# A change to a kernel

A Trainium2 kernel in raw Bass. Each change is traced through the code before it is run; then its result is given, and at the end why.

## The inputs

From the reference program:

~~~python
D_MODEL = 1024
BATCH = 1
SEQ = 512
DEPTH = 2
N_MIXERS = 2
N_GLA = (DEPTH + 1) // 2
N_POOL = DEPTH // 2
EPS = 1e-6
D_FF = 2816
GLA_HEADS = 4
GLA_KD = D_MODEL // 2
GLA_VD = D_MODEL
GLA_DK = GLA_KD // GLA_HEADS
GLA_DV = GLA_VD // GLA_HEADS
GATE_RANK = 16
GATE_TAU = 16.0
CHUNK = 64
POOL_WINDOWS = (2, 4, 8, 16)
POOL_GROUPS = len(POOL_WINDOWS)
POOL_GC = D_MODEL // POOL_GROUPS
MEM_LEN = 256
X_HEADS = 4
X_DH = D_MODEL // X_HEADS
kernel_name = "hybrid_gla_pool_macaron_memxattn"
_drawn_inputs = setup_inputs
def setup_inputs(seed: int = 0) -> dict:
    key = jax.random.key(seed)
    ks = iter(jax.random.split(key, 40))
    def nrm(shape, fan_in):
        return jax.random.normal(next(ks), shape, jnp.float32) * (fan_in ** -0.5)
    def gain(shape):
        return 1.0 + 0.02 * jax.random.normal(next(ks), shape, jnp.float32)
    def small(shape):
        return 0.01 * jax.random.normal(next(ks), shape, jnp.float32)
    D = D_MODEL
    return {
        "x": jax.random.normal(next(ks), (BATCH, SEQ, D), jnp.float32),
        "mem": jax.random.normal(next(ks), (BATCH, MEM_LEN, D), jnp.float32),
        "n_ffn1": gain((DEPTH, D)),
        "ffn1_w_gu": nrm((DEPTH, D, 2 * D_FF), D),
        "ffn1_w_down": nrm((DEPTH, D_FF, D), D_FF),
        "n_mix": gain((DEPTH, D)),
        "gla_w_in": nrm((N_GLA, D, 2 * GLA_KD + 2 * GLA_VD), D),
        "gla_w_g1": nrm((N_GLA, D, GATE_RANK), D),
        "gla_w_g2": nrm((N_GLA, GATE_RANK, GLA_KD), GATE_RANK),
        "gla_b_g": small((N_GLA, GLA_KD)),
        "gla_onorm": gain((N_GLA, GLA_DV)),
        "gla_w_out": nrm((N_GLA, GLA_VD, D), GLA_VD),
        "pool_w": nrm((N_POOL, POOL_GROUPS, POOL_GC, POOL_GC), POOL_GC),
        "pool_b": small((N_POOL, POOL_GROUPS, POOL_GC)),
        "pool_scale": gain((N_POOL, D)),
        "n_xattn": gain((DEPTH, D)),
        "n_mem": gain((DEPTH, D)),
        "x_w_q": nrm((DEPTH, D, D), D),
        "x_w_kv": nrm((DEPTH, D, 2 * D), D),
        "x_w_o": nrm((DEPTH, D, D), D),
        "n_ffn2": gain((DEPTH, D)),
        "ffn2_w_gu": nrm((DEPTH, D, 2 * D_FF), D),
        "ffn2_w_down": nrm((DEPTH, D_FF, D), D_FF),
        "n_final": gain((D,)),
    }
def setup_inputs(seed=0):
    import zlib
    import numpy as np
    out = dict(_drawn_inputs(seed))
    spreads = {}
    factors = {'n_ffn1': 4.032,
     'gla_b_g': 8.0,
     'gla_onorm': 5.109,
     'pool_b': 8.0,
     'pool_scale': 19.359,
     'n_xattn': 8.0,
     'n_mem': 8.0,
     'n_ffn2': 6.351,
     'n_final': 8.442}
    for name, (base, spread) in spreads.items():
        noise = np.random.default_rng([zlib.crc32(name.encode()), seed]).standard_normal(out[name].shape)
        drawn = base * np.exp(spread * noise) if base else spread * noise
        out[name] = __import__('jax').numpy.asarray(drawn.astype(out[name].dtype))
    for name, factor in factors.items():
        out[name] = (out[name] * factor).astype(out[name].dtype)
    return out
~~~

## The kernel

This version passes the check below. Parts that the changes do not touch are left out, as marked.

~~~python
from collections import namedtuple
from contextlib import ExitStack
import concourse.bass as bass
from concourse import mybir
F32 = mybir.dt.float32
F32R = mybir.dt.float32r
I32 = mybir.dt.int32
ALU = mybir.AluOpType
ACT = mybir.ActivationFunctionType
AX_X = mybir.AxisListType.X
P = 128
KB = 1024
def trunk(nc, io, out):
    _, SEQ, D = io.x.shape
    MEM = io.mem.shape[1]
    D_FF = io.ffn1_w_down.shape[1]
    T = SEQ // P
    C = D // P
# ... lines 19 to 23 left out
    TAU = 16.0
# ... lines 25 to 32 left out
    COLS = 256
    assert (SEQ, D, DK, DV, MT, FC) == (512, 1024, P, 2 * P, 2, 22)
    at, slot_end, slot_rows = {}, [], []
    Place = namedtuple("Place", "slot part out")
    placed = {"parts": 0, "outs": 0}
    def place(name, parts, outs, rows=0):
        at[name] = Place(len(slot_end), placed["parts"], placed["outs"])
        placed["parts"] += parts
        placed["outs"] += outs
        if rows:
            slot_end.append(placed["parts"])
            slot_rows.append(rows)
# ... lines 45 to 75 left out
    def place_rest():
        place_ffn(1)
        place_ffn(2)
        place_cross_keys(1)
        for h in range(4):
            place(("xv", 1, h), 2, 2, C)
        place("pool", 8, 8, C)
# ... lines 83 to 89 stand in the diff
    SLOTS = len(slot_end)
    OUTS = placed["outs"]
    LAST = 8
    H_BASE = {0: 0, 1: 8, 2: 16, 3: 24, 4: 32, 6: 40, 7: 48}
    ctx = ExitStack()
    with ctx:
        def sb(name, shape, dt=F32):
            return ctx.enter_context(nc.sbuf_tensor(name, shape, dt))
        def sem(name):
            return ctx.enter_context(nc.semaphore(name))
        x = sb("x", [P, C, SEQ])
        h_hi, h_lo = sb("h_hi", [P, C, SEQ], F32R), sb("h_lo", [P, C, SEQ], F32R)
        raw = sb("raw", [P, 2, C, COLS])
        w_hi, w_lo = sb("w_hi", [P, 2, C, COLS], F32R), sb("w_lo", [P, 2, C, COLS], F32R)
        rms = sb("rms", [P, SEQ])
        rms_tok = sb("rms_tok", [P, T])
        acc = sb("acc", [P, SEQ])
        t = sb("t", [P, 2, SEQ])
        sq = sb("sq", [P, 2, SEQ])
        ident, mask = sb("ident", [P, P]), sb("mask", [P, P])
        mean_d, mean_dv = sb("mean_d", [P, P]), sb("mean_dv", [P, 1])
        eps, idle = sb("eps", [P, 1]), sb("idle", [P, 1])
# ... lines 112 to 124 left out
        NR = sum(r.shape[0] for r in rows)
        cols = sb("cols", [P, NR])
        def col(name, c):
            return cols[:, at_row[name] + c:at_row[name] + c + 1]
        def gain(f, c):
# ... lines 130 to 135 stand in the diff
                    e.enter_context(nc.sbuf_tensor(f"below_{name}", [P, offset // 4], F32))
                return e.enter_context(nc.sbuf_tensor(name, shape, dt))
        x_tok = region("x_tok", 0, [P, T, D])
        vec_rows = region("vec_rows", 88 * KB, [P, P])
        first_rows = region("first_rows", 89 * KB, [P, P])
# ... lines 141 to 147 left out
        S = region("S", 52 * KB, [P, 2, DV])
# ... lines 149 to 181 left out
        y_tok = region("y_tok", 0, [P, T, D])
        ps = ctx.enter_context(nc.psum_tensor("ps", [P, 8, 512], F32))
        names = """first_loaded first_cols_done vec_loaded gates_loaded identity_ready consts_ready mask_ready
# ... lines 185 to 192 left out
                mem_loaded mem_squared mem_root mem_rms_ready mem_scaled mem_transposed m_hi_ready
                m_lo_ready xk_hi_ready xv_hi_ready xq_hi_ready scores_done max_ready neg_max_ready exp_done
                sum_inverted p_ready p_transposed pT_hi_ready pT_lo_ready xo_hi_ready
# ... lines 196 to 220 stand in the diff
            return nc.tensor.matmul(out_ap, left[1], right[0], start=False, stop=last)
        @block.sync
        def _(sp):
            def load_x(g):
                sp.dma_start(x_tok[:, :, g * COLS:(g + 1) * COLS],
                             io.x[0].rearrange("(t p) d -> p t d", p=P)[:, :, g * COLS:(g + 1) * COLS])\
                  .then_inc(x_loaded[g], 16)
            def load(w, split_before, nrows, src):
                if split_before is not None:
                    sp.wait_ge(sig.w_lo_ready, split_before)
                sp.dma_start(raw[:, w % 2, 0:nrows, :], src).then_inc(raw_loaded[w % 2], 16)
            def columns(weight, first_row, nrows, first_col):
                view = weight.rearrange("(k p) n -> p k n", p=P)
                return view[:, first_row:first_row + nrows, bass.ds(first_col, COLS)]
            def load_fixed(name, weight, first_row, nrows, first_col):
                w = at[name].slot
                load(w, w - 1 if w >= 2 else None, nrows, columns(weight, first_row, nrows, first_col))
            def load_ffn(n):
                layer = n // 2
                gu, down = ((io.ffn1_w_gu, io.ffn1_w_down), (io.ffn2_w_gu, io.ffn2_w_down))[n % 2]
# ... lines 241 to 249 stand in the diff
                    load(w0, w0 - 1 + 2 * j, C, columns(gu[layer], 0, C, j * COLS))
                    load(w0 + 1, w0 + 2 * j, C, columns(gu[layer], 0, C, j * COLS + D_FF))
                w0 = at[("down", n, 0, 0)].slot
                with sp.Fori(0, 2) as i:
# ... lines 254 to 264 left out
            def load_cross(i):
                for pair in range(4):
                    load_fixed(("xq", i, pair), io.x_w_q[i], 0, C, pair * COLS)
                if i == 0:
# ... lines 269 to 276 stand in the diff
                    load_fixed(name, io.gla_w_out[0], 0, 4, name[2] * COLS)
                elif name[0] != "c":
                    first = {"Q": 0, "K": D // 2, "V": D, "R": 2 * D}[name[0]]
                    load_fixed(name, io.gla_w_in[0], 0, C, first + int(name[1]) * COLS)
# ... lines 281 to 286 left out
            load_cross_keys(1)
            load_cross_values(1)
            w = at["pool"].slot
# ... lines 290 to 298 stand in the diff
        @block.gpsimd
        def _(pool):
            nc.gpsimd.memset(ident[:], 0.0).then_inc(sig.consts_ready, 1)
            nc.gpsimd.memset(mask[:], 1.0).then_inc(sig.consts_ready, 1)
            nc.gpsimd.memset(mean_d[:], 1.0 / D).then_inc(sig.consts_ready, 1)
            nc.gpsimd.memset(mean_dv[:], 1.0 / DV).then_inc(sig.consts_ready, 1)
            nc.gpsimd.memset(eps[:], EPS).then_inc(sig.consts_ready, 1)
            pool.wait_ge(sig.consts_ready, 5)
            nc.gpsimd.affine_select(out=ident[:], in_=ident[:], compare_op=ALU.not_equal, fill=1.0, base=0,
                                    pattern=[[-1, P]], channel_multiplier=1).then_inc(sig.identity_ready, 1)
# ... lines 309 to 313 left out
            def pool_last_groups():
                nc.gpsimd.memset(sums_last[:, :, :, 0:PAD], 0.0).then_inc(sig.last_window, 1)
                pool.wait_ge(sig.last_window, 1)
                pool.wait_ge(sig.norm_ready, RMS_FEEDS.index(5) + 1)
# ... lines 318 to 320 left out
                for g in (2, 3):
# ... lines 322 to 338 left out
                    nc.gpsimd.tensor_tensor(src[:, :, body], src[:, :, body],
                                            inv_count[:, g, PAD - 1:PAD].unsqueeze(1).broadcast_to([P, 2, SEQ - PAD]),
                                            ALU.mult).then_inc(sig.last_window, 1)
                    windows += 3
                    pool.wait_ge(sig.last_window, windows)
# ... lines 344 to 361 stand in the diff
                row += vec.shape[0]
            add_squares(1)
# ... lines 364 to 370 stand in the diff
              .then_inc(sig.scanmask_ready, 1)
            pool.wait_ge(sig.qin_ready, HEADS)
            pool.wait_ge(sig.decay_ready, HEADS)
# ... lines 374 to 376 left out
            pool.wait_ge(sig.part_done, at[("gu", 1, 0)].part)
# ... lines 378 to 384 left out
        def _(pe):
            def chunk_bank(o):
                if o >= 4:
                    pe.wait_ge(sig.evacuated, o - 3)
                return o % 4
            def weights(s, kk, c):
                cs = slice(c * P, (c + 1) * P)
                return w_hi[:, s, kk, cs], w_lo[:, s, kk, cs]
            def project(name, right, nrows=C, k0=0, feed=None, n=SEQ, middle=None, new=None):
                w = at[name].slot
                pe.wait_ge(sig.w_lo_ready, w + 1)
                if feed is not None:
                    banks = [chunk_bank(at[name].out + c) for c in range(2)]
                    for kk in range(nrows):
                        pe.wait_ge(sig.h_ready, H_BASE[feed] + kk + 1)
                        for c in range(2):
                            last = three_products(ps[:, banks[c], :], weights(w % 2, kk, c),
                                                  (right[0][:, kk, :], right[1][:, kk, :]), kk == 0, kk == nrows - 1)
                            if kk == nrows - 1:
                                last.then_inc(sig.part_done, 1)
                    norm(feed)
                    return
                for c in range(2):
                    bank = chunk_bank(at[name].out + c)
                    for kk in range(nrows):
                        if new is not None and c == 0:
                            pe.wait_ge(new[0], new[1] + kk + 1)
                        last = three_products(ps[:, bank, 0:n], weights(w % 2, kk, c),
                                              (right[0][:, k0 + kk, 0:n], right[1][:, k0 + kk, 0:n]),
                                              kk == 0, kk == nrows - 1)
                    last.then_inc(sig.part_done, 1)
                    if middle is not None and c == 0:
                        middle()
            def project_rows(name, left, tiles, middle=None):
                w = at[name].slot
                pe.wait_ge(sig.w_lo_ready, w + 1)
                for tt in range(tiles):
                    bank = chunk_bank(at[name].out + tt)
                    ts = slice(tt * P, (tt + 1) * P)
                    for kk in range(C):
                        last = three_products(ps[:, bank, 0:COLS], (left[0][:, kk, ts], left[1][:, kk, ts]),
                                              (w_hi[:, w % 2, kk, :], w_lo[:, w % 2, kk, :]), kk == 0, kk == C - 1)
                    last.then_inc(sig.part_done, 1)
# ... lines 428 to 434 stand in the diff
                    last = nc.tensor.matmul(ps[:, 4, :], mean_d[:], acc[:], start=True, stop=True)
                if f in TOK_FEEDS:
# ... lines 437 to 442 stand in the diff
                for tt in range(T):
                    last = nc.tensor.matmul(ps[:, 4, tt * P:(tt + 1) * P], rms_tok[:, tt:tt + 1].broadcast_to([P, P]),
                                            ident[:], start=True, stop=True)
                last.then_inc(sig.rms_spread, 1)
# ... lines 447 to 456 stand in the diff
                        pe.wait_ge(sig.w_lo_ready, w0 + s + 1 + 2 * j)
                        for c in range(2):
                            o = o0 + 2 * s + c
                            pe.wait_ge(sig.evacuated, o - 3 + 4 * j)
# ... lines 461 to 463 left out
                            last.then_inc(sig.part_done, 1)
# ... lines 465 to 467 left out
                with pe.Fori(0, 2) as i:
                    for pair in range(2):
                        for g, (k0, nrows) in enumerate(GROUPS):
                            s = 3 * pair + g
                            pe.wait_ge(sig.w_lo_ready, w0 + s + 1 + 6 * i)
                            pe.wait_ge(sig.mid_ready, FC * n + k0 + nrows)
                            for c in range(2):
                                o = o0 + 2 * pair + c
                                if g == 0:
                                    pe.wait_ge(sig.evacuated, o - 3 + 4 * i)
                                for kk in range(nrows):
                                    last = three_products(ps[:, o % 4, :], weights((w0 + s) % 2, kk, c),
# ... lines 480 to 498 stand in the diff
                    pe.wait_ge(sig.z_biased, HEADS)
                else:
                    pe.wait_ge(sig.s_ready, 7 * h)
                for tt in range(T):
                    ts = slice(tt * P, (tt + 1) * P)
                    nc.tensor.transpose(ps[:, 4, ts], k[:, h % 2, ts], ident[:])
                pe.wait_ge(sig.qk_lo_ready, h + 1)
                for tt in range(T):
                    ts = slice(tt * P, (tt + 1) * P)
# ... lines 508 to 510 left out
            def gla_updates(h):
                pe.wait_ge(sig.kst_lo_ready, h + 1)
                pe.wait_ge(sig.at_ready, h + 1)
                pe.wait_ge(sig.evacuated, at[f"V{h}"].out + T)
                for n in UPDATE_ORDER:
                    if n == UPDATE_ORDER[-1] and h > 0:
                        pe.wait_ge(sig.o_scaled, 2 * h)
                    tt, half = n // 2, n % 2
# ... lines 519 to 523 left out
            def gla_outputs(h):
                pe.wait_ge(sig.at_lo_ready, h + 1)
                pe.wait_ge(sig.qin_lo_ready, h + 1)
                for c in range(2):
                    bank = chunk_bank(at[f"c{h}"].out + c)
                    vs = slice(c * P, (c + 1) * P)
                    for tt in range(T):
                        ts = slice(tt * P, (tt + 1) * P)
# ... lines 532 to 573 left out
            def scores(i, h):
# ... lines 575 to 583 left out
                for tt in range(T):
                    ts = slice(tt * P, (tt + 1) * P)
# ... lines 586 to 614 left out
            def cross(i):
                hh = (h_hi, h_lo)
# ... lines 617 to 649 left out
            def project_cross_out(i, pair):
                name = ("xo", i, pair)
                w = at[name].slot
                pe.wait_ge(sig.w_lo_ready, w + 1)
                for c in range(2):
                    bank = chunk_bank(at[name].out + c)
                    for kk in range(C):
                        if pair == 0 and c == 0 and kk % 2 == 0:
                            pe.wait_ge(sig.evacuated, at[("pv", i, kk // 2)].out + 2)
                        last = three_products(ps[:, bank, :], weights(w % 2, kk, c), (xo_hi[:, kk, :], xo_lo[:, kk, :]),
                                              kk == 0, kk == C - 1)
                    last.then_inc(sig.part_done, 1)
            ffn(0, between=transpose_vectors)
            hh, oo = (h_hi, h_lo), (o_hi, o_lo)
            project("Q0", hh, feed=1)
            pe.wait_ge(sig.g_lo_ready, 1)
            for kk in range(C):
                last = three_products(ps[0:RANK, 6, :], (g1_hi[:, kk, :], g1_lo[:, kk, :]),
                                      (h_hi[:, kk, :], h_lo[:, kk, :]), kk == 0, kk == C - 1)
            last.then_inc(sig.g1_done, 1)
            spread_rms(1)
            project("K0", hh)
# ... lines 672 to 678 stand in the diff
                    .then_inc(sig.z_done, 1)
            project_rows("V0", hh, T)
            project("R0", hh)
# ... lines 682 to 727 left out
            pe.wait_ge(sig.w_lo_ready, w + 1)
            for g in range(4):
                pe.wait_ge(sig.p_lo_ready, g + 1)
                for c in range(2):
# ... lines 732 to 736 left out
                    last.then_inc(sig.part_done, 1)
            cross(1)
            ffn(3)
            for piece in range(2 * T):
                tile, half = piece % T, piece // T
# ... lines 742 to 748 stand in the diff
                    m = 4 * half + c
                    if tile == 0:
                        pe.wait_ge(sig.y_ready, m + 1)
                    last = nc.tensor.transpose(ps[:, OUT_BANK[piece], c * P:(c + 1) * P],
# ... lines 753 to 755 left out
        def _(act):
            def hi_part(out_ap, in_ap, **kw):
                return nc.scalar.activation(out_ap, in_ap, ACT.Copy, **kw)
            def split_hi(s, loaded, done, nrows):
                act.wait_ge(raw_loaded[s], loaded)
                if done is not None:
                    act.wait_ge(sig.part_done, done)
                hi_part(w_hi[:, s, 0:nrows, :], raw[:, s, 0:nrows, :]).then_inc(sig.w_hi_ready, 1)
            def split_next(w):
                if w + 2 < SLOTS:
                    split_hi(w % 2, 16 * ((w + 2) // 2 + 1), slot_end[w], slot_rows[w + 2])
            def feed(f, m):
# ... lines 768 to 778 stand in the diff
                    nc.scalar.activation(rms_tok[:], ps[:, 5, 0:T], ACT.Sqrt, bias=eps[:]).then_inc(sig.tok_root, 1)
# ... lines 780 to 786 stand in the diff
                    for c in range(2):
                        act.wait_ge(sig.evacuated, o0 + c + 1 + 4 * j)
                        nc.scalar.activation(t[:, c, :], t[:, c, :], ACT.Silu).then_inc(sig.silu_done, 1)
                    split_hi(w0 % 2, j * 16 + 16 * ((w0 + 2) // 2 + 1), p0 + 2 + 4 * j, C)
                    for c in range(2):
                        act.wait_ge(sig.evacuated, o0 + c + 3 + 4 * j)
                        hi_part(mid_hi[:, 2 * j + c, :], t[:, c, :]).then_inc(sig.mid_hi_ready, 1)
# ... lines 794 to 799 stand in the diff
                            for m in (2 * pair, 2 * pair + 1):
                                feed(FEED_AFTER[n], m)
                        split_next(at[("down", n, pair, g)].slot)
            def part(name, c):
                act.wait_ge(sig.part_done, at[name].part + c + 1)
                return (at[name].out + c) % 4
# ... lines 806 to 809 left out
            def gates_ln():
                for pair, z in enumerate((u, gate[1])):
                    act.wait_ge(sig.gate_exp, pair + 1)
                    nc.scalar.activation(z[:], z[:], ACT.Ln, bias=1.0).then_inc(sig.gate_ln, 1)
            def decayed_qk(h, meanwhile=None):
# ... lines 815 to 817 left out
                nc.scalar.activation(e[:, 1, :], e[:, 0, :], ACT.Exp, scale=-1.0 / TAU).then_inc(sig.exp_ready, 1)
                nc.scalar.activation(e[:, 0, :], e[:, 0, :], ACT.Exp, scale=1.0 / TAU).then_inc(sig.exp_ready, 1)
# ... lines 820 to 830 left out
            def entering_q(h):
# ... lines 832 to 834 left out
                nc.scalar.activation(decay[:], b[:, h, :].rearrange("p (n c) -> p n c", c=CH)[:, :, CH - 1], ACT.Exp,
                                     scale=1.0 / TAU).then_inc(sig.decay_ready, 1)
# ... lines 837 to 865 left out
            def memory_scale(i):
                act.wait_ge(sig.mem_loaded, 16 * (i + 1))
                junk = (e, t)[i]
                for mt in range(MT):
                    if mt:
                        act.wait_ge(sig.mem_squared, MT * i + mt)
                    nc.scalar.activation(junk[:].rearrange("p a b -> p (a b)"), mem_tok[i][:, mt, :], ACT.Square,
                                         scale=float(D) ** -0.5, accum_out=mem_rms[:, mt:mt + 1])\
# ... lines 874 to 877 left out
                for mt in range(MT):
                    nc.scalar.activation(mem_tok[i][:, mt, :], mem_tok[i][:, mt, :], ACT.Copy,
                                         scale=mem_rms[:, mt:mt + 1]).then_inc(sig.mem_scaled, 1)
            def memory(i):
                for c in range(C):
                    act.wait_ge(sig.mem_transposed, C * i + c // 2 * 2 + 2)
                    hi_part(mem_norm[i][0][:, c, 0:MEM], ps[:, 4 + c // 2, (c % 2) * MEM:(c % 2 + 1) * MEM],
                            scale=col("n_mem", i * C + c)).then_inc(sig.m_hi_ready, 1)
# ... lines 886 to 891 left out
            def pool_output(m):
# ... lines 893 to 897 left out
                nc.scalar.activation(t[:, m % 2, :], ps[:, o % 4, :], ACT.Identity, bias=pool_shift[:, m:m + 1],
                                     scale=col("pool_scale", m)).then_inc(sig.evacuated, 1)
# ... lines 900 to 907 left out
            def softmax(i, h):
                n = HEADS * i + h
                act.wait_ge(sig.neg_max_ready, n + 1)
                for tt in range(T):
                    nc.scalar.activation(p_tok[:, h, tt, :],
                                         ps[:, 4 + 2 * (h % 2) + tt // 2, (tt % 2) * MEM:(tt % 2 + 1) * MEM],
                                         ACT.Exp, bias=sbias[:, tt:tt + 1], scale=rms_tok[:, tt:tt + 1],
                                         accum_out=ssum[:, tt:tt + 1]).then_inc(sig.exp_done, 1)
# ... lines 916 to 951 left out
            def cross(i):
# ... lines 953 to 982 left out
                for pair in range(4):
                    for m in (2 * pair, 2 * pair + 1):
                        feed(4 * i + 3, m)
                    split_next(at[("xo", i, pair)].slot)
# ... lines 987 to 998 stand in the diff
            hi_part(g1_hi[:], g1[:]).then_inc(sig.g_hi_ready, 1)
            hi_part(g2_hi[:], g2[:]).then_inc(sig.g_hi_ready, 1)
            split_next(at["Q0"].slot)
            act.wait_ge(sig.gt_ready, 1)
            hi_part(gt_hi[:], gt[:]).then_inc(sig.gt_hi_ready, 1)
# ... lines 1004 to 1082 left out
            norm_roots(LAST)
            for piece in range(1, 2 * T, 2):
                tile, half = piece % T, piece // T
                act.wait_ge(sig.y_transposed, piece + 1)
# ... lines 1087 to 1092 stand in the diff
                return nc.vector.tensor_tensor(out_ap, value, hi.bitcast(F32), ALU.subtract)
            def scaled_lo_part(out_ap, value, scale, hi):
                return nc.vector.scalar_tensor_tensor(out_ap, value, scale, hi.bitcast(F32), ALU.mult, ALU.subtract)
            def split_lo(s, hi_count, nrows):
                dve.wait_ge(sig.w_hi_ready, hi_count)
                lo_part(w_lo[:, s, 0:nrows, :], raw[:, s, 0:nrows, :], w_hi[:, s, 0:nrows, :])\
                    .then_inc(sig.w_lo_ready, 1)
            def split_next(w):
                if w + 2 < SLOTS:
                    split_lo(w % 2, w + 3, slot_rows[w + 2])
            def part(name, c):
                dve.wait_ge(sig.part_done, at[name].part + c + 1)
# ... lines 1105 to 1111 stand in the diff
                    dve.wait_ge(sig.h_hi_ready, H_BASE[f] + m + 1)
                    scaled_lo_part(h_lo[:, m, :], x[:, m, :], gain(f, m), h_hi[:, m, :]).then_inc(sig.h_ready, 1)
            def norm_inverses(f):
                if f in SUM_FEEDS:
                    dve.wait_ge(sig.norm_root, SUM_FEEDS.index(f) + 1)
                    nc.vector.reciprocal(rms[:], rms[:]).then_inc(sig.norm_ready, 1)
                if f in TOK_FEEDS:
                    n = TOK_FEEDS.index(f) + 1
                    dve.wait_ge(sig.tok_root, n)
                    if f in (2, 6):
                        nc.vector.reciprocal(rms_tok[:], rms_tok[:]).then_inc(sig.tok_inverse, 1)
                        dve.wait_ge(sig.tok_inverse, f // 6 + 1)
                        nc.vector.tensor_scalar_mul(rms_tok[:], rms_tok[:], float(DH) ** -0.5)\
                          .then_inc(sig.tok_ready, 1)
                    else:
                        nc.vector.reciprocal(rms_tok[:], rms_tok[:]).then_inc(sig.tok_ready, 1)
                if f in SUM_FEEDS:
                    dve.wait_ge(sig.norm_ready, RMS_FEEDS.index(f) + 1)
                if f in TOK_FEEDS:
                    dve.wait_ge(sig.tok_ready, n)
            def spread_rms(f):
                dve.wait_ge(sig.rms_spread, SPREAD_FEEDS.index(f) + 1)
                nc.vector.tensor_copy(rms[:], ps[:, 4, :]).then_inc(sig.norm_ready, 1)
# ... lines 1135 to 1140 stand in the diff
                    for c in range(2):
                        dve.wait_ge(sig.part_done, p0 + c + 1 + 4 * j)
                        nc.vector.tensor_tensor(t[:, c, :], ps[:, (o0 + c) % 4, :], rms[:], ALU.mult)\
                          .then_inc(sig.evacuated, 1)
                    split_lo(w0 % 2, w0 + 3 + 2 * j, C)
                    for c in range(2):
                        dve.wait_ge(sig.part_done, p0 + c + 3 + 4 * j)
                        dve.wait_ge(sig.silu_done, FC * n + c + 1 + 2 * j)
                        nc.vector.tensor_tensor(t[:, c, :], t[:, c, :], ps[:, (o0 + 2 + c) % 4, :], ALU.mult)\
                          .then_inc(sig.evacuated, 1)
                    for c in range(2):
                        dve.wait_ge(sig.mid_hi_ready, FC * n + c + 1 + 2 * j)
                        lo_part(mid_lo[:, 2 * j + c, :], t[:, c, :], mid_hi[:, 2 * j + c, :]).then_inc(sig.mid_ready, 1)
# ... lines 1154 to 1235 left out
            def states(h):
                dve.wait_ge(sig.decay_ready, h + 1)
                for n in range(NCH - 1):
                    half, tt = n % 2, n // 2
# ... lines 1240 to 1311 left out
            def cross_keys(i, pairs):
                for pair in pairs:
                    for c in range(2):
                        kk = 2 * pair + c
# ... lines 1316 to 1439 left out
            def pooled_lo(g):
# ... lines 1441 to 1446 left out
                lo_part(p_lo[:, gs, :], means[g][:, :, PAD:], p_hi[:, gs, :]).then_inc(sig.p_lo_ready, 1)
            def pool_output(m):
                dve.wait_ge(sig.evacuated, at["pool"].out + m + 1)
                nc.vector.tensor_tensor(x[:, m, :], x[:, m, :], t[:, m % 2, :], ALU.add).then_inc(sig.x_ready, 1)
            def all_columns():
                dve.wait_ge(sig.cols_done, 1)
                nc.vector.tensor_copy(cols[:, 2 * C:], ps[:, 7, 2 * C:NR]).then_inc(sig.cols_ready, 1)
                dve.wait_ge(sig.cols_ready, 2)
                first_b, first_scale = at_row["pool_b"], at_row["pool_scale"]
# ... lines 1456 to 1474 stand in the diff
                dve.wait_ge(sig.g_hi_ready, n + 1)
                lo_part(lo[:], value[:], hi[:]).then_inc(sig.g_lo_ready, 1)
            spread_rms(1)
            query_key("Q0", q, float(DK) ** -0.5)
# ... lines 1479 to 1482 left out
            lo_part(gt_lo[:], gt[:], gt_hi[:]).then_inc(sig.gt_lo_ready, 1)
# ... lines 1484 to 1596 left out
            for piece in range(0, 2 * T, 2):
                tile, half = piece % T, piece // T
# ... lines 1599 to 1601 left out
def kernel(**inputs):
# ... lines 1603 to 1607 left out
    for name, value in inputs.items():
        array = np.ascontiguousarray(value)
        arrays[f"in_{name}"] = array
        io[name] = nc.dram_tensor(f"in_{name}", array.shape, mybir.dt.from_np(array.dtype), kind="ExternalInput").ap()
# ... lines 1612 to 1616 left out
~~~

## The check

Each version is built for the chip and then run in the instruction-level simulator with its race detector on. The run must end, and the outputs must be finite and agree with the reference within bounds. A version can fail by a data race, a semaphore race, a deadlock, NaN or inf, wrong values, a read of memory that it has not written, or a refusal by the build. The simulator fills memory that was never written with NaN and refuses most reads of bytes that still belong to an earlier tile.

## Change 1, to the kernel above

~~~diff
--- before.py
+++ after.py
@@ -83,7 +83,7 @@
         place_cross(1)
         place_ffn(3)
     for m in range(C):
-        place(("in", m), 1, 1)
+        place(("in", m), 1, 0)
     place_ffn(0)
     place_gla()
     place_rest()
@@ -130,6 +130,7 @@
             name, layer = (("n_ffn1", 0), ("n_mix", 0), ("n_xattn", 0), ("n_ffn2", 0), ("n_ffn1", 1), ("n_mix", 1),
                            ("n_xattn", 1), ("n_ffn2", 1), ("n_final", 0))[f]
             return col(name, layer * C + c)
+        sb("phase", [P, 120])
         def region(name, offset, shape, dt=F32):
             with ExitStack() as e:
                 if offset:
@@ -196,25 +197,29 @@
                 pads_zeroed counts_ready shift_ready up_ready window_ready mean_ready
                 up_gained last_up last_window last_mean p_hi_ready p_lo_ready
                 y_ready y_transposed y_out_by_dve y_out_by_act stored
-                tok_inverse tok_ready"""
+                tok_inverse tok_ready
+                first_w_hi first_w_lo x_in_act x_in_dve tok_squared"""
         sig = namedtuple("Semaphores", names)(*[sem(name) for name in names.split()])
         raw_loaded = [sem("raw_loaded_even"), sem("raw_loaded_odd")]
         x_loaded = [sem(f"x_loaded{g}") for g in range(4)]
+        first_w_loaded = [sem(f"first_w_loaded{r}") for r in range(3)]
         block = ctx.enter_context(nc.Block())
         FEED_AFTER = (1, 4, 5, 8)
         X_COUNTED = (1, 4, 5, 6, 8)
-        X_OUT = {0: ("in", 0), 2: ("OUT", 1, 0), 3: ("xo", 0, 0), 7: ("xo", 1, 0)}
+        X_OUT = {2: ("OUT", 1, 0), 3: ("xo", 0, 0), 7: ("xo", 1, 0)}
         def x_final(f, m):
             if f in X_OUT:
                 return sig.evacuated, at[X_OUT[f]].out + m + 1
             return sig.x_ready, C * X_COUNTED.index(f) + m + 1
         RMS_FEEDS = (0, 1, 3, 4, 5, 7)
-        SUM_FEEDS = (0, 3, 4, 7)
-        SPREAD_FEEDS = (1, 5)
-        TOK_FEEDS = (1, 2, 5, 6, LAST)
+        SUM_FEEDS = (3, 4, 7)
+        SPREAD_FEEDS = (0, 1, 5)
+        TOK_FEEDS = (0, 1, 2, 5, 6, LAST)
         UPDATE_ORDER = (0, 2, 1, 3, 4, 6, 5)
         UPDATES_BEFORE = (2, 4, 4, 4, 6, 7, 7)
         OUT_BANK = (4, 6, 7, 0, 1, 2, 3, 4)
+        IN_BANK = (4, 5, 6, 2, 3, 4, 5, 6)
+        FIRST_ROWS = 2
         def three_products(out_ap, left, right, first, last):
             nc.tensor.matmul(out_ap, left[0], right[0], start=first, stop=False)
             nc.tensor.matmul(out_ap, left[0], right[1], start=False, stop=False)
@@ -241,9 +246,11 @@
                 w0 = at[("gu", n, 0)].slot
                 first = 0
                 if n == 0:
-                    load_fixed(("gu", 0, 0), gu[layer], 0, C, 0)
-                    load_x(2)
-                    load_x(3)
+                    for r in range(4):
+                        load_x(r)
+                        part = slice(r * FIRST_ROWS, (r + 1) * FIRST_ROWS)
+                        sp.dma_start(raw[:, 0, part, :], columns(gu[layer], r * FIRST_ROWS, FIRST_ROWS, 0))\
+                          .then_inc(first_w_loaded[r] if r < 3 else raw_loaded[0], 16)
                     load_fixed(("gu", 0, 1), gu[layer], 0, C, D_FF)
                     first = 1
                 with sp.Fori(first, FC // 2) as j:
@@ -269,8 +276,6 @@
                     load_cross_values(0)
                 for pair in range(4):
                     load_fixed(("xo", i, pair), io.x_w_o[i], 0, C, pair * COLS)
-            load_x(0)
-            load_x(1)
             load_ffn(0)
             for name in GLA_ORDER:
                 if name[0] == "OUT":
@@ -290,9 +295,9 @@
             load(w, w - 1, C, io.pool_w[0].rearrange("g (k p) n -> p (g k) n", p=P))
             load_cross(1)
             load_ffn(3)
-            for piece in range(2 * T):
+            for piece in range(0, 2 * T, 2):
                 tile, half = piece % T, piece // T
-                sp.wait_ge((sig.y_out_by_dve, sig.y_out_by_act)[piece % 2], piece // 2 + 1)
+                sp.wait_ge(sig.y_out_by_dve, piece // 2 + 1)
                 sp.dma_start(out[0].rearrange("(t p) d -> p t d", p=P)[:, tile, half * 512:(half + 1) * 512],
                              y_tok[:, tile, half * 512:(half + 1) * 512]).then_inc(sig.stored, 16)
             sp.wait_ge(sig.stored, 2 * T * 16)
@@ -344,18 +349,17 @@
                     nc.gpsimd.tensor_tensor(src[:, :, pad], src[:, :, pad], up[:, 2 * g:2 * g + 2, pad], ALU.subtract)\
                       .then_inc(sig.last_mean, 1)
             def add_squares(f):
-                for m in range(C):
-                    pool.wait_ge(sig.sq_ready, C * f + m + 1)
+                for m in range(C - 1 if f == LAST else C):
+                    pool.wait_ge(sig.sq_ready, C * (f - 1) + m + 1)
                     if m == 0:
-                        if f > 0:
-                            pool.wait_ge(sig.norm_summed, f)
+                        if f > 1:
+                            pool.wait_ge(sig.norm_summed, f - 1)
                         if f == 2:
                             pool.wait_ge(sig.at_lo_ready, HEADS)
                         nc.gpsimd.tensor_copy(acc[:], sq[:, 0, :]).then_inc(sig.sq_added, 1)
                     else:
-                        pool.wait_ge(sig.sq_added, C * f + m)
+                        pool.wait_ge(sig.sq_added, C * (f - 1) + m)
                         nc.gpsimd.tensor_tensor(acc[:], acc[:], sq[:, m % 2, :], ALU.add).then_inc(sig.sq_added, 1)
-            add_squares(0)
             row = 0
             for vec in rows:
                 pool.dma_start(vec_rows[row:row + vec.shape[0], :], vec).then_inc(sig.vec_loaded, 16)
@@ -364,7 +368,7 @@
             pool.wait_ge(sig.part_done, at["Q0"].part)
             pool.dma_start(g1[:], io.gla_w_g1[0].rearrange("(k p) r -> p k r", p=P)).then_inc(sig.gates_loaded, 16)
             pool.dma_start(g2[:], io.gla_w_g2[0]).then_inc(sig.gates_loaded, 16)
-            pool.wait_ge(sig.norm_summed, 2)
+            pool.wait_ge(sig.norm_summed, 1)
             nc.gpsimd.memset(acc[:], 1.0).then_inc(sig.scanmask_ready, 1)
             pool.wait_ge(sig.scanmask_ready, 1)
             nc.gpsimd.memset(acc[:].rearrange("p (n c) -> p n c", c=CH)[:, :, 0:1], 0.0)\
@@ -428,7 +432,7 @@
                     if middle is not None and tt == 1:
                         middle()
             def norm(f):
-                pe.wait_ge(sig.sq_added, C * (f + 1))
+                pe.wait_ge(sig.sq_added, C * f)
                 pe.wait_ge(sig.consts_ready, 5)
                 last = None
                 if f in SUM_FEEDS:
@@ -437,6 +441,15 @@
                     for tt in range(T):
                         last = nc.tensor.matmul(ps[:, 5, tt:tt + 1], acc[:, tt * P:(tt + 1) * P], mean_d[:, 0:1],
                                                 start=True, stop=True)
+                last.then_inc(sig.norm_summed, 1)
+            def last_norm():
+                pe.wait_ge(sig.sq_added, C * LAST - 1)
+                for tt in range(T):
+                    ts = slice(tt * P, (tt + 1) * P)
+                    if tt == 0:
+                        pe.wait_ge(sig.sq_ready, C * LAST)
+                    nc.tensor.matmul(ps[:, 5, tt:tt + 1], acc[:, ts], mean_d[:, 0:1], start=True, stop=False)
+                    last = nc.tensor.matmul(ps[:, 5, tt:tt + 1], sq[:, 1, ts], mean_d[:, 0:1], start=False, stop=True)
                 last.then_inc(sig.norm_summed, 1)
             def spread_rms(f):
                 pe.wait_ge(sig.tok_ready, TOK_FEEDS.index(f) + 1)
@@ -447,10 +460,59 @@
             def transpose_vectors():
                 pe.wait_ge(sig.vec_loaded, 16 * len(rows))
                 nc.tensor.transpose(ps[:, 7, 0:NR], vec_rows[0:NR, :], ident[0:NR, 0:NR]).then_inc(sig.cols_done, 1)
+            def transpose_in(m):
+                if m % 2 == 0:
+                    pe.wait_ge(x_loaded[m // 2], 16)
+                if m >= 5:
+                    pe.wait_ge(sig.h_ready, m - 4)
+                    pe.wait_ge(sig.x_in_act if m == 6 else sig.x_in_dve, m // 6 if m == 6 else (m - 3) // 2)
+                for tt in range(T):
+                    last = nc.tensor.transpose(ps[:, IN_BANK[m], tt * P:(tt + 1) * P],
+                                               x_tok[:, tt, m * P:(m + 1) * P], ident[:])
+                last.then_inc(sig.part_done, 1)
+            def warm(times):
+                for _ in range(times):
+                    nc.tensor.matmul(ps[:, 7, :], mean_d[:], mean_d[:].unsqueeze(1).broadcast_to([P, T, P]),
+                                     start=True, stop=True)
+            def first_project():
+                pe.wait_ge(sig.consts_ready, 5)
+                warm(1)
+                pe.wait_ge(sig.identity_ready, 1)
+                pe.wait_ge(sig.first_loaded, 16)
+                nc.tensor.transpose(ps[:, 7, 0:2 * C], first_rows[0:2 * C, :], ident[0:2 * C, 0:2 * C])\
+                  .then_inc(sig.first_cols_done, 1)
+                transpose_in(0)
+                transpose_in(1)
+                pe.wait_ge(sig.cols_ready, 1)
+                warm(1)
+                for kk in range(C):
+                    pe.wait_ge(sig.h_ready, kk + 1)
+                    if kk % FIRST_ROWS == 0:
+                        if kk < C - FIRST_ROWS:
+                            pe.wait_ge(sig.first_w_lo, kk // FIRST_ROWS + 1)
+                        else:
+                            pe.wait_ge(sig.w_lo_ready, 1)
+                    for c in range(2):
+                        last = three_products(ps[:, c, :], weights(0, kk, c), (h_hi[:, kk, :], h_lo[:, kk, :]),
+                                              kk == 0, kk == C - 1)
+                        if kk == C - 1:
+                            last.then_inc(sig.part_done, 1)
+                    if kk + 2 < C:
+                        transpose_in(kk + 2)
+            def first_spread():
+                pe.wait_ge(sig.x_in_act, 3)
+                pe.wait_ge(sig.h_ready, C)
+                spread_rms(0)
             def ffn(n, between=None):
                 hh = (h_hi, h_lo)
-                for s in range(2):
-                    project(("gu", n, s), hh, feed=(0, 3, 4, 7)[n] if s == 0 else None)
+                if n == 0:
+                    first_project()
+                    pe.wait_ge(sig.x_in_act, 2)
+                    pe.wait_ge(sig.x_in_dve, 3)
+                    project(("gu", 0, 1), hh, middle=first_spread)
+                else:
+                    project(("gu", n, 0), hh, feed=(None, 3, 4, 7)[n])
+                    project(("gu", n, 1), hh)
                 w0, o0 = at[("gu", n, 0)].slot, at[("gu", n, 0)].out
                 with pe.Fori(1, FC // 2) as j:
                     for s in range(2):
@@ -480,19 +542,6 @@
                                                           (mid_hi[:, k0 + kk, :], mid_lo[:, k0 + kk, :]),
                                                           k0 + kk == 0, k0 + kk == FC - 1)
                                 last.then_inc(sig.part_done, 1)
-            pe.wait_ge(sig.identity_ready, 1)
-            for m in range(C):
-                if m == 1:
-                    pe.wait_ge(sig.first_loaded, 16)
-                    nc.tensor.transpose(ps[:, 7, 0:2 * C], first_rows[0:2 * C, :], ident[0:2 * C, 0:2 * C])\
-                      .then_inc(sig.first_cols_done, 1)
-                if m % 2 == 0:
-                    pe.wait_ge(x_loaded[m // 2], 16)
-                bank = chunk_bank(m)
-                for tt in range(T):
-                    last = nc.tensor.transpose(ps[:, bank, tt * P:(tt + 1) * P], x_tok[:, tt, m * P:(m + 1) * P],
-                                               ident[:])
-                last.then_inc(sig.part_done, 1)
             def gla_scores(h):
                 pe.wait_ge(sig.kst_ready, h + 1)
                 if h == 0:
@@ -672,7 +721,7 @@
             pe.wait_ge(sig.g_lo_ready, 2)
             pe.wait_ge(sig.gt_lo_ready, 1)
             pe.wait_ge(sig.norm_ready, 2)
-            pe.wait_ge(sig.tok_ready, 1)
+            pe.wait_ge(sig.tok_ready, TOK_FEEDS.index(1) + 1)
             for h in range(HEADS):
                 hs = slice(h * DK, (h + 1) * DK)
                 three_products(ps[:, 4 + h, :], (g2_hi[:, hs], g2_lo[:, hs]), (gt_hi[:], gt_lo[:]), True, True)\
@@ -742,7 +791,7 @@
                 if piece == 0:
                     pe.wait_ge(sig.evacuated, OUTS)
                 if piece == T:
-                    norm(LAST)
+                    last_norm()
                 if piece == 2 * T - 1:
                     pe.wait_ge(sig.y_out_by_dve, 1)
                 for c in range(4):
@@ -768,11 +817,20 @@
                 act.wait_ge(*x_final(f, m))
                 if f in H_BASE:
                     hi_part(h_hi[:, m, :], x[:, m, :], scale=gain(f, m)).then_inc(sig.h_hi_ready, 1)
-                if C * f + m >= 2:
-                    act.wait_ge(sig.sq_added, C * f + m - 1)
+                if C * (f - 1) + m >= 2:
+                    act.wait_ge(sig.sq_added, C * (f - 1) + m - 1)
                 nc.scalar.activation(sq[:, m % 2, :], x[:, m, :], ACT.Square).then_inc(sig.sq_ready, 1)
+            def first_root():
+                for tt in range(T):
+                    if tt >= 2:
+                        act.wait_ge(sig.tok_squared, tt - 1)
+                    nc.scalar.activation((t, sq)[tt % 2][:].rearrange("p a b -> p (a b)"), x_tok[:, tt, :], ACT.Square,
+                                         scale=float(D) ** -0.5, accum_out=rms_tok[:, tt:tt + 1])\
+                      .then_inc(sig.tok_squared, 1)
+                act.wait_ge(sig.tok_squared, T)
+                nc.scalar.activation(rms_tok[:], rms_tok[:], ACT.Sqrt, bias=eps[:]).then_inc(sig.tok_root, 1)
             def norm_roots(f):
-                act.wait_ge(sig.norm_summed, f + 1)
+                act.wait_ge(sig.norm_summed, f)
                 if f in SUM_FEEDS:
                     nc.scalar.activation(rms[:], ps[:, 4, :], ACT.Sqrt, bias=eps[:]).then_inc(sig.norm_root, 1)
                 if f in TOK_FEEDS:
@@ -780,7 +838,10 @@
             def load_silu():
                 nc.scalar.activation(idle[:], eps[:], ACT.Silu)
             def ffn(n, between=None):
-                norm_roots((0, 3, 4, 7)[n])
+                if n == 0:
+                    first_root()
+                else:
+                    norm_roots((None, 3, 4, 7)[n])
                 load_silu()
                 w0, p0, o0 = at[("gu", n, 0)].slot, at[("gu", n, 0)].part, at[("gu", n, 0)].out
                 with act.Fori(0, FC // 2) as j:
@@ -794,6 +855,8 @@
                     split_hi((w0 + 1) % 2, j * 16 + 16 * ((w0 + 3) // 2 + 1), p0 + 4 + 4 * j, C)
                 if between is not None:
                     between()
+                if n == 3:
+                    nc.scalar.activation(idle[:], eps[:], ACT.Sqrt)
                 for pair in range(C // 2):
                     for g in range(len(GROUPS)):
                         if g == len(GROUPS) - 1:
@@ -987,12 +1050,23 @@
             act.dma_start(first_rows[0:2 * C, :], rows[0]).then_inc(sig.first_loaded, 16)
             act.wait_ge(sig.consts_ready, 5)
             load_silu()
+            def copy_in(m):
+                act.wait_ge(sig.h_ready, m + 1)
+                hi_part(x[:, m, :], ps[:, IN_BANK[m], :]).then_inc(sig.x_in_act, 1)
             act.wait_ge(sig.cols_ready, 1)
             for m in range(C):
-                feed(0, m)
-                if m == 2:
-                    split_hi(0, 16, None, C)
+                act.wait_ge(sig.part_done, at[("in", m)].part + 1)
+                hi_part(h_hi[:, m, :], ps[:, IN_BANK[m], :], scale=gain(0, m)).then_inc(sig.h_hi_ready, 1)
+                if m % FIRST_ROWS == 0:
+                    r = m // FIRST_ROWS
+                    rows_now = slice(m, m + FIRST_ROWS)
+                    act.wait_ge(first_w_loaded[r] if r < 3 else raw_loaded[0], 16)
+                    hi_part(w_hi[:, 0, rows_now, :], raw[:, 0, rows_now, :])\
+                        .then_inc(sig.first_w_hi if r < 3 else sig.w_hi_ready, 1)
+                elif m >= 3:
+                    copy_in(m - 2)
             split_hi(1, 16, None, C)
+            copy_in(7)
             ffn(0)
             norm_roots(1)
             act.wait_ge(sig.gates_loaded, 32)
@@ -1087,6 +1161,9 @@
                 act.wait_ge(sig.tok_ready, len(TOK_FEEDS))
                 nc.scalar.activation(y_tok[:, tile, half * 512:(half + 1) * 512], ps[:, OUT_BANK[piece], :], ACT.Copy,
                                      scale=rms_tok[:, tile:tile + 1]).then_inc(sig.y_out_by_act, 1)
+                act.wait_ge(sig.y_out_by_act, piece // 2 + 1)
+                act.dma_start(out[0].rearrange("(t p) d -> p t d", p=P)[:, tile, half * 512:(half + 1) * 512],
+                              y_tok[:, tile, half * 512:(half + 1) * 512]).then_inc(sig.stored, 16)
         @block.vector
         def _(dve):
             def lo_part(out_ap, value, hi):
@@ -1105,7 +1182,7 @@
                 return (at[name].out + c) % 4
             def feed(f, m):
                 if f == LAST:
-                    dve.wait_ge(sig.sq_ready, C * f + m + 1)
+                    dve.wait_ge(sig.sq_ready, C * (f - 1) + m + 1)
                     dve.wait_ge(*x_final(f, m))
                     nc.vector.tensor_scalar_mul(x[:, m, :], x[:, m, :], gain(f, m)).then_inc(sig.y_ready, 1)
                 elif f in H_BASE:
@@ -1135,6 +1212,8 @@
                 dve.wait_ge(sig.norm_ready, RMS_FEEDS.index(f) + 1)
             def ffn(n, between=None):
                 norm_inverses((0, 3, 4, 7)[n])
+                if n == 0:
+                    spread_rms(0)
                 w0, p0 = at[("gu", n, 0)].slot, at[("gu", n, 0)].part
                 o0 = at[("gu", n, 0)].out
                 with dve.Fori(0, FC // 2) as j:
@@ -1456,19 +1535,27 @@
                 nc.vector.tensor_tensor(pool_shift[:], cols[:, first_b:first_b + C],
                                         cols[:, first_scale:first_scale + C],
                                         ALU.mult).then_inc(sig.shift_ready, 1)
+            dve.wait_ge(sig.first_cols_done, 1)
+            nc.vector.tensor_copy(cols[:, 0:2 * C], ps[:, 7, 0:2 * C]).then_inc(sig.cols_ready, 1)
+            dve.wait_ge(sig.cols_ready, 1)
             for m in range(C):
-                bank = part(("in", m), 0)
-                nc.vector.tensor_copy(x[:, m, :], ps[:, bank, :]).then_inc(sig.evacuated, 1)
-                if m == 0:
-                    dve.wait_ge(sig.first_cols_done, 1)
-                    nc.vector.tensor_copy(cols[:, 0:2 * C], ps[:, 7, 0:2 * C]).then_inc(sig.cols_ready, 1)
-                    dve.wait_ge(sig.cols_ready, 1)
-                else:
-                    feed(0, m - 1)
-                if m == 3:
-                    split_lo(0, 1, C)
-            feed(0, C - 1)
+                dve.wait_ge(sig.h_hi_ready, m + 1)
+                scaled_lo_part(h_lo[:, m, :], ps[:, IN_BANK[m], :], gain(0, m), h_hi[:, m, :]).then_inc(sig.h_ready, 1)
+                if m % FIRST_ROWS == 0:
+                    r = m // FIRST_ROWS
+                    rows_now = slice(m, m + FIRST_ROWS)
+                    if r < 3:
+                        dve.wait_ge(sig.first_w_hi, r + 1)
+                    else:
+                        dve.wait_ge(sig.w_hi_ready, 1)
+                    lo_part(w_lo[:, 0, rows_now, :], raw[:, 0, rows_now, :], w_hi[:, 0, rows_now, :])\
+                        .then_inc(sig.first_w_lo if r < 3 else sig.w_lo_ready, 1)
+                elif m < C - 1:
+                    nc.vector.tensor_copy(x[:, m - 1, :], ps[:, IN_BANK[m - 1], :]).then_inc(sig.x_in_dve, 1)
             split_lo(1, 2, C)
+            nc.vector.tensor_copy(x[:, C - 2, :], ps[:, IN_BANK[C - 2], :]).then_inc(sig.x_in_dve, 1)
+            dve.wait_ge(sig.x_in_act, 4)
+            dve.wait_ge(sig.x_in_dve, 4)
             ffn(0, between=all_columns)
             norm_inverses(1)
             for n, (lo, value, hi) in enumerate(((g1_lo, g1, g1_hi), (g2_lo, g2, g2_hi))):
~~~

### Trace

1. Hunks in order.
- `place(("in", m), 1, 0)`: the input transposes no longer count as outs, so `("gu",0,0)` has part 8, out 0.
- `sb("phase", [P, 120])`: 480 bytes per partition ahead of the regions.
- New semaphores: `first_w_hi`, `first_w_lo`, `x_in_act`, `x_in_dve`, `tok_squared`, `first_w_loaded[0..2]`.
- Feed 0 leaves `X_OUT` and `SUM_FEEDS`, and joins `SPREAD_FEEDS` and `TOK_FEEDS`. `IN_BANK` and `FIRST_ROWS` are new.
- SP: `load_x(r)` interleaves with two-row loads of `raw[:, 0]`, and SP stores even pieces only.
- Pool: `add_squares(0)` is removed, counts shift by C, LAST adds 7 chunks, the `norm_summed` wait goes 2→1.
- PE: shifted `norm`, new `last_norm`, `transpose_in`, `warm`, `first_project`, `first_spread`; the old transposes are removed; the `tok_ready` index changes.
- ACT: shifted `feed`, `first_root`, a dummy Sqrt, `copy_in`, a row-wise hi split, stores of odd pieces.
- DVE: shifted `feed`, `spread_rms(0)`, `h_lo` read from PSUM, a row-wise lo split, copies of even `x` chunks.

2. Do the part counts hold? PE issues in0, in1, then after kk=0..5 in2..in7, giving `part_done` 1..8. kk=7 gives 9 and 10. ACT's wait `at[("in", m)].part + 1` = m+1 names transpose m, since matmuls complete in program order (the Trainium skill, "TensorE: Matmul & The Clock Gate"). DVE's `p0 + c + 1` = 9, 10 matches banks 0 and 1.

3. Who reads each input bank, and in what order? For chunk m, ACT reads after `part_done`, and DVE reads after `h_hi_ready` m+1.
- Odd m: ACT's `copy_in(m)` waits `h_ready` m+1, so it follows DVE's read.
- Even m: DVE copies in iteration m+1, after ACT's read of m.
- `x_in_act` counts m=1,3,5,7 as 1..4. `x_in_dve` counts m=0,2,4,6 as 1..4.
- Concurrent pairs sit on different banks. At iteration 3 ACT copies bank 5 while DVE reads banks 2 and 6. At iteration 7 ACT copies chunk 5 (bank 4) while DVE reads bank 6. DVE's chunk-6 copy reads bank 5 while `copy_in(7)` reads bank 6.

4. Is bank reuse guarded?
- m=5, bank 4 (held chunk 0): waits `h_ready` 1 and `x_in_dve` (5-3)//2=1.
- m=6, bank 5 (chunk 1): waits `h_ready` 2 and `x_in_act` 1.
- m=7, bank 6 (chunk 2): waits `h_ready` 3 and `x_in_dve` 2.
- `("gu",0,1)` has outs 2 and 3, so banks 2 and 3 (chunks 3, 4). `x_in_act` 2 covers chunk 3 and `x_in_dve` 3 covers chunk 4.
- `spread_rms(0)` writes bank 4 (chunk 5) after `x_in_act` 3 and `h_ready` 8.
- Banks 5 and 6 are next written by `norm(1)`, after the g1 matmuls' predecessors. Both follow waits on `evacuated`, which DVE raises only after `x_in_act` 4 and `x_in_dve` 4.

5. Is bank 7 safe? `warm(1)` writes it, then the transpose overwrites columns 0:16 on the same engine in order. DVE reads after `first_cols_done`. The second `warm` follows `pe.wait_ge(sig.cols_ready, 1)`. The matmul operands are fp32 `mean_d` and a broadcast giving 4×128 = 512 columns, one bank, read after `consts_ready` 5. `transpose_vectors` comes later on PE.

6. Can the opening loop deadlock?
- ACT m=0 needs in0 and `first_w_loaded[0]`. DVE gives `h_ready` 1 and `first_w_lo` 1, so PE kk=0 runs and issues in2.
- ACT m=3 needs in3 (after kk=1, `h_ready` 2), then `copy_in(1)` needs `h_ready` 2.
- in5 (after kk=3) needs `x_in_dve` 1, from DVE iteration 1.
- in6 needs `x_in_act` 1, from ACT iteration 3. in7 needs `x_in_dve` 2, from DVE iteration 3.
- kk=6 waits `w_lo_ready` 1, from DVE iteration 6, which needs `h_hi_ready` 7, then `w_hi_ready` 1 from ACT iteration 6, which needs in6.
- After c=0 of `("gu",0,1)` PE waits `tok_ready` 1. DVE raises it after `x_in_act` 4 and `tok_root` 1. ACT's `copy_in(7)` and `first_root` wait only on `h_ready` 8 and on ACT's own counts. `split_hi(1, 16, ...)` needs SP's unconditional load.
No cycle appears.

7. Do the weight counts still mean "slot 0 finished"? `raw_loaded[0]` still gains 16 for slot 0, from r=3. `w_hi_ready` 1 and `w_lo_ready` 1 come from the last row pair. SP's next write of `raw[:, 0]` waits `w0 - 1 + 2*j` = 1. DVE had waited `first_w_hi` 1..3, so ACT's earlier reads completed. DVE's earlier lo reads precede that increment on its strict FIFO queue. ACT's rewrite of `w_hi[:, 0]` waits `part_done` 10. Each first load has its own semaphore, so no partial sum can meet a wait of 16.

8. Is `first_root` ordered?
- It reads all of `x_tok`. ACT waited `part_done` 8, raised by in7, after PE waited on all four `x_loaded`.
- Junk goes to `t`, `sq`, `t`, `sq`, with `tok_squared` tt-1 guarding reuse.
- Sqrt waits `tok_squared` 4.
- DVE next writes `t` after `tok_root`. ACT next writes `sq` itself, after its own wait.
- The value is sum(x²/D), Sqrt with eps, reciprocal, then spread to `rms`.
- Which tensor next takes the offset-0 region is left out. `mid_hi` is written by ACT later, and `mid_lo` by DVE after `tok_root`.

9. Do the feed indices agree?
- `norm_ready`: feed 0's spread gives 1, equal to `RMS_FEEDS.index(0)+1`.
- `norm_root` counts only 3, 4, 7, on both sides through `SUM_FEEDS`.
- `tok_root`, `tok_ready` and `rms_spread` use `.index`. The literal 1 on PE became 2, and `len(TOK_FEEDS)` = 6 matches.
- `tok_inverse` is untouched.
- `norm(1)` waits `sq_added` 8 and gives `norm_summed` 1, matching `norm_roots(1)` and the Pool's wait.
- `norm_roots(1)` rewrites `rms_tok` after PE's spread read, ordered through `norm_summed`.
- Any literal counts on `evacuated`, `tok_ready` or `sq_*` in the omitted lines are left out.

10. Does LAST close?
- ACT m=7 waits `sq_added` 56+7-1 = 62, the add of chunk 5 from `sq[:, 1]`. `sq_ready` reaches 64.
- The Pool adds m=0..6, so `sq_added` reaches 63. `last_norm` waits 63 and 64.
- Each tt's start/accumulate pair is adjacent. The next `start=True` clears bank 5's bits only after the prior pair finished, and data stays (the Trainium skill, "PSUM — Partial Sum Buffer").
- `OUT_BANK` avoids bank 5. `norm_summed` reaches 8, equal to `norm_roots(8)`.

11. Stores: ACT waits on its own `y_out_by_act` before each DMA. `stored` totals 4×16 + 4×16 = 128, and SP waits only for that full value. The dummy Sqrt writes `idle`, which ACT's `load_silu` also writes and nothing reads. Many waits on ACT's later increments lie between those writes.

12. Space grows by 480 bytes, and the total cannot be formed. Eight semaphores are added to a list that is partly left out.

13. No fault is traced in the printed lines. The riskiest new access is PE's overwrite of bank 4 in `first_spread`, closed by `pe.wait_ge(sig.x_in_act, 3)` with `h_ready` 8. Next comes the refill of `raw[:, 0]`, which rests on DVE's queue order. The forecast is a pass, with a data race the likeliest alternative.

Verdict before the run: it passes the check (chance of passing: 70 in 100).

### Result

The version passed the check. It also gave the right result on a Trainium2 chip.

## Why change 1 passed

A near version failed with a data race:

~~~text
PsumBankConflict: PSUM bank conflict (core 0): DVE READ(ps) and the earlier Activation READ(ps) both use PSUM bank 5, partitions 0-31, and nothing orders them: the earlier instruction is Activation instruction #6 and engine DVE is only synchronized with Activation instructions through #5.
Prior Instruction I-6959 : ACT Activation out=[dt.float32@x_set+512:[[4096, 128], [1, 512]]] in=[dt.float32@ps_set+2560:[[4096, 128], [1, 512]], 0, 1, 0] func=ActivationFunctionType.Copy  update:S[x_in_act]++1
[cut]
~~~

From that version to this one:

~~~diff
--- before.py
+++ after.py
@@ -1051,4 +1051,7 @@
             act.wait_ge(sig.consts_ready, 5)
             load_silu()
+            def copy_in(m):
+                act.wait_ge(sig.h_ready, m + 1)
+                hi_part(x[:, m, :], ps[:, IN_BANK[m], :]).then_inc(sig.x_in_act, 1)
             act.wait_ge(sig.cols_ready, 1)
             for m in range(C):
@@ -1061,8 +1064,8 @@
                     hi_part(w_hi[:, 0, rows_now, :], raw[:, 0, rows_now, :])\
                         .then_inc(sig.first_w_hi if r < 3 else sig.w_hi_ready, 1)
-                elif m < C - 1:
-                    hi_part(x[:, m, :], ps[:, IN_BANK[m], :]).then_inc(sig.x_in_act, 1)
+                elif m >= 3:
+                    copy_in(m - 2)
             split_hi(1, 16, None, C)
-            hi_part(x[:, C - 1, :], ps[:, IN_BANK[C - 1], :]).then_inc(sig.x_in_act, 1)
+            copy_in(7)
             ffn(0)
             norm_roots(1)
~~~

The tight place is the opening loop, where ACT and DVE both read each `IN_BANK` bank. The deciding rule comes from the Trainium skill, "PSUM — Partial Sum Buffer": two engines on one bank × quadrant collide, reads against reads included. The message agrees.

In the near version ACT issued `hi_part(x[:, m, :], ps[:, IN_BANK[m], :])` for m = 1, 3, 5 directly after the `h_hi` write of the same chunk. That write raises `h_hi_ready`, which releases DVE's `scaled_lo_part(h_lo[:, m, :], ps[:, IN_BANK[m], :], ...)` on the same bank. For m=1, `IN_BANK[1]` is 5. I-6959 reads `ps_set+2560` (5×512), writes `x_set+512` (chunk 1) and raises `x_in_act`. DVE was synchronized through ACT's #5, the `h_hi` write that the code issues just before the copy, and not through the copy, #6. The DVE read is cut from the message, but the code fixes it as `scaled_lo_part` for m=1: DVE's later reads of bank 5, for chunk 6, follow `h_hi_ready` 7, which ACT raises after #6.

Here `copy_in` opens with `act.wait_ge(sig.h_ready, m + 1)`, so the copy follows DVE's read of that chunk. `copy_in(m - 2)` runs it two iterations later, and `copy_in(7)` carries the same wait. While ACT copies chunks 1, 3, 5, 7 (banks 5, 2, 4, 6), DVE's unordered reads use other banks. PE refills bank 5 only after `x_in_act` 1. The near version on a chip: not run.

The trace in hindsight. Step 3 decided it: it tied `copy_in(m)` to `h_ready` m+1 and compared the banks of concurrent reads. Step 13 ranked bank 4 in `first_spread` as riskiest; the near run points at `copy_in`'s wait.

Step 4 is false in "Banks 5 and 6 are next written by `norm(1)`". `norm(1)` writes bank 5; the next printed write of bank 6 is the g1 product into `ps[0:RANK, 6, :]`. The `evacuated` waits still order both. Step 3 is false for m=6 in "DVE copies in iteration m+1": `elif m < C - 1` skips iteration 7, and the chunk-6 copy follows `split_lo(1, 2, C)` after the loop, still after ACT's read of that chunk.

Left-out lines carried step 4 (outs 2 and 3), step 8 (the offset-0 region), steps 9 and 10 (omitted counts) and step 12 (space, semaphores). The pass settles these for the check, along with step 7's refill of `raw[:, 0]`.

To carry over. When a change lets ScalarE and VectorE both read one PSUM bank, list every read of that bank and find the wait between each cross-engine pair, reads against reads included. Check first the instruction that follows the increment releasing the other engine, since that increment does not cover it.
